# A change to a kernel

A Trainium2 kernel in raw Bass. Each change is traced through the code before it is run; then its result is given, and at the end why.

## The inputs

From the reference program:

~~~python
D_MODEL = 1024
BATCH = 1
SEQ = 512
DEPTH = 2
N_A_LAYERS = DEPTH // 2
N_B_LAYERS = DEPTH - N_A_LAYERS
MLSTM_HEADS = 8
MLSTM_QK_DIM = D_MODEL // 2 // MLSTM_HEADS
MLSTM_V_DIM = D_MODEL // MLSTM_HEADS
MLSTM_CHUNK = 64
MLSTM_SPLITS = [MLSTM_HEADS * MLSTM_QK_DIM, MLSTM_HEADS * MLSTM_QK_DIM, MLSTM_HEADS * MLSTM_V_DIM,
                MLSTM_HEADS * MLSTM_V_DIM, MLSTM_HEADS, MLSTM_HEADS]
MLSTM_IN = sum(MLSTM_SPLITS)
FOX_HEADS = 16
FOX_HEAD_DIM = D_MODEL // FOX_HEADS
FOX_BLOCK = 128
D_FF = 2816
CONV_WIDTH = 3
EPS = 1e-6
GRID_W = 64
CTX_LEN = 256
CHUNK = 128
A_GROUPS = 4
A_W = D_MODEL // 2
A_GROUP_DIM = A_W // A_GROUPS
B_HEAD_DIM = 64
B_W = D_MODEL // 2
B_HEADS = B_W // B_HEAD_DIM
WIN_H = 8
WIN_W = 16
MIX_IN = 2 * A_W + 3 * B_W
MIX_OUT = A_W + B_W
CONV_K = 31
CONV_W = D_MODEL
FFN = 4 * D_MODEL
N_EVEN = (DEPTH + 1) // 2
N_ODD = DEPTH // 2
NEG = -1e30
_drawn_inputs = setup_inputs
def setup_inputs(seed=0):
    out = dict(first_inputs(seed))
    for name, value in second_inputs(seed + 1).items():
        if name != "x":
            out[name + "_2"] = value
    return out
def setup_inputs(seed=0):
    import zlib
    import numpy as np
    out = dict(_drawn_inputs(seed))
    spreads = {}
    factors = {'ctx_2': 7.063,
     'c_ctx_2': 3.069,
     'norm_g_2': 3.366,
     'ln_v_g_2': 8.0,
     'b_sp_2': 7.914,
     'rpb_2': 64.0,
     'b_pw1_2': 35.934,
     'b_dw_2': 26.412,
     'ln_c_g_2': 41.724,
     'ln_c_b_2': 64.0,
     'b_pw2_2': 64.0}
    for name, (base, spread) in spreads.items():
        noise = np.random.default_rng([zlib.crc32(name.encode()), seed]).standard_normal(out[name].shape)
        drawn = base * np.exp(spread * noise) if base else spread * noise
        out[name] = __import__('jax').numpy.asarray(drawn.astype(out[name].dtype))
    for name, factor in factors.items():
        out[name] = (out[name] * factor).astype(out[name].dtype)
    return out
~~~

## The kernel

This version passes the check below. Parts that the changes do not touch are left out, as marked.

~~~python
from contextlib import ExitStack
import concourse.bass as bass
from concourse import mybir
ALU = mybir.AluOpType
ACT = mybir.ActivationFunctionType
AX = mybir.AxisListType
F32 = mybir.dt.float32
F32R = mybir.dt.float32r
P = 128
T = 512
TB = T // P
D = 1024
DT = D // P
# ... lines 14 to 36 left out
ROW = {}
# ... lines 38 to 45 left out
    for name, count in VECTORS:
# ... lines 47 to 57 left out
FOX_HEADS = 16
# ... lines 59 to 63 left out
        for part, n in enumerate((8, 8, 6)):
# ... lines 65 to 67 left out
        for part in range(4):
# ... lines 69 to 88 left out
NORM = {name: i for i, name in enumerate(NORMS)}
LAST_BANKS = {name: i + 1 for i, name in enumerate(("m_out", "f0_down2", "x_out", "n_out", "s0_down3", "p_2", "s1_down3"))}
# ... lines 91 to 94 left out
def build(nc, a, out, consts):
    plan, chunks = linear_plan()
    with ExitStack() as ctx:
        arena = ctx.enter_context(nc.sbuf_tensor("arena", [P, 212736 // 4], F32))
        origin = 16512
        def at(name, offset, shape, dt=F32):
            return nc.alloc_sbuf_tensor_at(name, shape, dt, offset=origin + offset)
        def sem(name):
            return ctx.enter_context(nc.semaphore(name))
        K = 1024
        HP = 64
        X = at("X", 0, [P, DT, T])
        Y = at("Y", 16 * K, [P, DT, T])
# ... lines 108 to 117 left out
        VT = at("VT", 184 * K + 512, [P, VBLOCKS * P])
        S = at("S", 188 * K, [P, 4, T])
# ... lines 120 to 130 left out
        ident = small("ident", [P, P])
# ... lines 132 to 144 left out
        mx = small("mx", [P, 4, 4])
        rsum = small("rsum", [P, 4, 4])
# ... lines 147 to 156 left out
        tok = small("tok", [P, 48])
# ... lines 158 to 160 left out
        gate_w = [[at(f"gw{i}_{part}", base + 2 * K * j, [P, DT, width], F32R if j else F32)
# ... lines 162 to 166 left out
        mrows = at("mrows", 128 * K, [P, 7, T])
        o_tm = at("o_tm", 16 * K, [P, TB, D])
        mL = at("mL", 188 * K, [P, 2, 1280])
        mN = at("mN", 198 * K, [P, T])
        xK = at("xK", 112 * K, [P, DT, T])
# ... lines 172 to 182 stand in the diff
        g_tm = at("g_tm", 24 * K, [P, TB, 512])
        nK = at("nK", 112 * K, [P, 4, T])
        nV = at("nV", 120 * K, [P, TB, 512])
        cK = at("cK", 128 * K, [P, 4, CTX])
        cV = at("cV", 132 * K, [P, 2, 512])
# ... lines 188 to 195 left out
        sel = at("sel", 112 * K, [P, 2, 16 * HP])
# ... lines 197 to 201 left out
        M = ctx.enter_context(nc.psum_tensor("M", [P, 4, 512], F32))
# ... lines 203 to 205 left out
        chunk_used = sem("chunk_used")
# ... lines 207 to 255 left out
        fx = {k: sem(f"fx_{k}") for k in ("bc", "n0", "s", "m", "e", "p", "t", "pt", "o", "y")}
        na = {k: sem(f"na_{k}") for k in ("s", "m", "e", "p", "t", "pt", "o", "y")}
# ... lines 258 to 263 left out
        done = sem("done")
# ... lines 265 to 268 left out
        def wait_read(eng, name, g):
            n = group_of(name, g)
            eng.wait_ge(pair_read[n % 2], n // 2 + 1)
        def wait_all_read(eng, name):
            last = plan[name]["groups"] - 1
            wait_read(eng, name, last - 1)
            wait_read(eng, name, last)
        first_use = lambda name, g: group_of(name, g) // 2
        used_after = lambda name: 4 + 2 * group_of(name, plan[name]["groups"])
# ... lines 278 to 280 left out
        def fill_act(act, name, ready, shift, after, n=T, after_upper=None, tiles=range(DT)):
            if after:
                act.wait_ge(chunk_used, after)
            for t in tiles:
                if t == KC and after_upper:
                    act.wait_ge(chunk_used, after_upper)
# ... lines 287 to 292 left out
        def fill_dve(dve, name, produce, shift, after, n=T, after_upper=None):
            def low(t):
                if t == KC and after_upper:
                    dve.wait_ge(chunk_used, after_upper)
# ... lines 297 to 303 left out
            if after:
                dve.wait_ge(chunk_used, after)
# ... lines 306 to 312 left out
        def squares_act(act, name, src, stage):
            st = plan[stage]
            first = 8 * NORM[name]
            def evacuate(i, p, g):
                if not in_last(stage, g):
                    wait_read(act, stage, g)
                for m in range(2):
# ... lines 320 to 324 left out
                    if first + m - 1 > 0:
                        act.wait_ge(n_ss, g * 2 + (first + m - 1))
# ... lines 327 to 337 left out
        def norm_act(act, name, src, ready, blocks=TB):
# ... lines 339 to 345 left out
            act.activation(root[:, 0:n], M[:, 0, 0:n], ACT.Ln, bias=eps[:, 0:1], scale=1.0 / D).then_inc(n_sd, 1)
            act.wait_ge(n_sd, i + 1)
            act.activation(root[:, 0:n], root[:, 0:n], ACT.Exp, scale=-0.5).then_inc(n_row, 1)
        def unscaled_act(act, name, source, weight, after):
            first = 8 * NORM[name]
            for t in range(DT):
                act.wait_ge(x_ready, RESIDS[source] + t + 1)
                act.wait_ge(n_ss, first + t - 1)
                act.activation(SQ[:, t % 2, :], X[:, t, :], ACT.Square).then_inc(n_sq, 1)
                if t == 0:
                    act.wait_ge(chunk_used, after)
# ... lines 357 to 369 left out
        def pre_dve(dve, name, src, gain, shift, after, blocks=TB):
# ... lines 371 to 374 left out
        def residual_dve(dve, name, gain, between=None):
# ... lines 376 to 380 left out
            for t in range(DT):
                if t >= 4:
                    dve.wait_ge(x_ready, b + t - 3)
                dve.scalar_tensor_tensor(S[:, t % 4, :], Y[:, t, :], gain(t), row, ALU.mult, ALU.mult).then_inc(r_t, 1)
# ... lines 385 to 389 left out
        def split_hi(act, chunk):
            j = chunk % SLOTS
            act.wait_ge(raw_landed[j], 32 * (chunk // SLOTS + 1))
            act.wait_ge(chunk_used, chunk + 1)
            act.activation(w_hi[:, j, :], raw[:, j, :], ACT.Copy).then_inc(hi_done, 1)
# ... lines 395 to 398 left out
        def group_steps(eng, name, split, evacuate, spare=None):
            for g in range(plan[name]["groups"]):
                n = group_of(name, g)
                last = name in LAST_BANKS and g == plan[name]["groups"] - 1
# ... lines 403 to 408 left out
                if evacuate:
                    if not last:
                        eng.wait_ge(chunk_used, 2 * n + 6)
# ... lines 412 to 415 left out
        def last_bank_wait(eng, name, g, m):
            if m == 0:
                eng.wait_ge(bank_done, LAST_BANKS[name])
            else:
                eng.wait_ge(chunk_used, 2 * group_of(name, g) + 6)
# ... lines 421 to 426 left out
        def gate_weights_act(act, n):
            act.wait_ge(g_dma, 32 if n == 0 else 48)
            act.activation(gate_w[n][1][:], gate_w[n][0][:], ACT.Copy).then_inc(g_hi, 1)
# ... lines 430 to 432 left out
        def ffn1_act(act, layer):
# ... lines 434 to 436 left out
            for part in range(3):
                def up(i, p, g):
                    u = g + (base + 8 * part)
                    act.wait_ge(hid_l, g + (base + 8 * part) + 1)
                    for h in range(2):
# ... lines 442 to 446 left out
                        act.activation(S[:, h, :], SQ[:, h, :], ACT.Identity, bias=VT[:, ds(t + cb, 1)],
                                       scale=VT[:, ds(t + (cw + 88), 1)]).then_inc(f_a, 1)
# ... lines 449 to 451 left out
                    act.activation(hid_hi[:, ds(g, 1), :], S[:, 3:4, :], ACT.Copy).then_inc(hid_h, 1)
# ... lines 453 to 464 left out
                def down(i, p, g):
                    act.activation(two(Y, g), G[:, 2 * p:2 * p + 2, :], ACT.Copy).then_inc(pair_read[p], 1)
                groups(act, f"f{layer}_down{part}", split_hi,
                       (down, None, squares_act(act, f"fpost{layer}", Y, f"f{layer}_down2"))[part])
        def ffn1_dve(dve, link, layer, spare=None):
            base = HIDDEN[f"f{layer}"]
            cw = ROW["ffn_conv_w"] + 132 * layer
            for part in range(3):
# ... lines 473 to 515 left out
                if layer == 1 and part == 2:
                    dve.wait_ge(mod_ok, 2)
                    pre_dve(dve, "ctx", ct, lambda t: cgain[:, t:t + 1], lambda t: cmod[:, t:t + 1],
                            used_after("f1_up2"), 2)
                groups(dve, f"f{layer}_down{part}", split_lo, down if part else None, spare)
        MOD_UNITS = [(layer, block, quarter) for layer in range(2) for block in range(12) for quarter in range(4)]
        def mod_loads(pool, first, end):
            for n in range(first, end):
# ... lines 524 to 529 left out
        def modulation_steps(dve, link, layer):
            first = 48 * layer
            for n in range(first, first + 48):
                _, block, quarter = MOD_UNITS[n]
                sums = [(0, mod_acc)] + ([(8, ctx_acc)] if layer == 0 and block < 4 else [])
                cols = slice(block * 512, block * 512 + 512)
# ... lines 536 to 547 left out
                            one = dve.scalar_tensor_tensor(acc[:, cols], w, c, acc[:, cols], ALU.mult, ALU.add)
                        if kk == 0 or i < len(sums) - 1:
                            link(one)
                    if i == len(sums) - 1:
                        one.then_inc(mod_used, 1)
                yield
# ... lines 554 to 560 stand in the diff
            pool.wait_ge(setup_p, 3)
            for c in range(0, P, 32):
                pool.dma_start(rp[:, c:c + 31], a["rpb_2"].rearrange("a h r c -> (a h r) c")).then_inc(rp_dma, 16)
            for q in range(5):
                if q >= 2:
                    pool.wait_ge(tb_b, 2 * q - 2)
                pool.dma_start(sel[:, q % 2, :], consts["sel"][:, q * 16 * HP:(q + 1) * 16 * HP]
# ... lines 568 to 573 left out
        def mod_columns(pe, layer, first, end):
            if first == 0:
                pe.wait_ge(mod_used, 48 * layer + 48)
            for j in range(first, end):
                src = mod_acc[:, j * P:j * P + P] if j < 48 else ctx_acc[:, (j - 48) * P:(j - 48) * P + P]
                mm = pe.matmul(M[:, 3, j:j + 1], src, ones[:, 0:1], start=(j == 0), stop=(j >= 47),
                               skip_group_check=True)
# ... lines 581 to 608 left out
        def mlstm_pe(pe, linear, linear_units, gate_rows, from_h, squares_behind):
# ... lines 610 to 618 left out
            def row(h):
                if h:
                    pe.wait_ge(ml["p"], 4 * h - 1)
                pe.matmul(M[:, 0, :], ident[0:8, h:h + 1].to_broadcast([8, P]), root[0:8, :], start=True,
                          stop=True).then_inc(ml["bc"], 1)
            def score(h, s, bank, col):
                hs = slice(HP * (h % 2), HP * (h % 2) + HP)
                return pe.matmul(M[:, bank, col:col + T - s * P], mK[hs, h // 2, s * P:s * P + P],
                                 mQ[hs, h // 2, s * P:T], start=(col == 0), stop=True, skip_group_check=True)
            def values(h):
                pe.wait_ge(ml["p"], 4 * h + 4)
                if h:
                    pe.wait_ge(ml["y"], h)
                wait_read(pe, f"m_v{h // 2}", 0)
                for b in range(TB):
                    for s in range(b + 1):
                        mm = pe.matmul(M[:, 2 + b // 2, (b % 2) * (P + 1):(b % 2 + 1) * (P + 1)],
                                       m_part(h, s)[:, (b - s) * P:(b - s) * P + P], mV[:, s, h, :],
                                       start=(b % 2 == 0 and s == 0), stop=(b % 2 == 1 and s == b),
                                       skip_group_check=True)
                mm.then_inc(ml["num"], 1)
            def turn(t, bank):
                pe.wait_ge(ml["y"], t + 1)
                for b in range(TB):
                    mm = pe.transpose(bank[:, b * P:b * P + P], o_tm[:, b, t * P:t * P + P], ident[:])
                mm.then_inc(ml["t"], 1)
# ... lines 645 to 669 left out
            work = woven()
            for h in range(8):
                units = iter([True] * WOVEN_UNITS[h])
                def unit():
                    if next(units, False):
                        next(work)
# ... lines 676 to 705 left out
        def mlstm_act(act):
            def evacuations(name):
                g = int(name[3])
                if name[2] == "q":
                    def out(i, p, _):
                        act.activation(two(mQ, g), G[:, 2 * p:2 * p + 2, :], ACT.Copy,
                                       scale=0.125).then_inc(pair_read[p], 1)
                elif name[2] == "k":
                    def out(i, p, _):
                        act.activation(two(mK, g), G[:, 2 * p:2 * p + 2, :], ACT.Copy).then_inc(pair_read[p], 1)
                elif name[2] == "v":
                    def out(i, p, _):
# ... lines 718 to 720 left out
                        for b in range(TB):
                            one = act.activation(mV[:, b, 2 * g:2 * g + 2, 0:P],
                                                 tokens_out(p)[:, b].rearrange("p (h n) -> p h n", h=2), ACT.Copy,
                                                 scale=token_root[:, b:b + 1])
# ... lines 725 to 738 left out
            act.activation(log_T[:], M[:, 1, 0:TB], ACT.Copy).then_inc(log_c, 1)
            act.wait_ge(log_c, 1)
            act.activation(token_root[:], log_T[:], ACT.Exp, scale=-0.5).then_inc(log_c, 1)
            act.wait_ge(row_d, 1)
            act.activation(mrows[0:8, 2, :], mrows[0:8, 2, :], ACT.Exp).then_inc(row_a, 1)
            act.wait_ge(row_a, 1)
            act.activation(mrows[0:8, 2, :], mrows[0:8, 2, :], ACT.Ln, bias=1.0).then_inc(row_a, 1)
            finish(keys)
            act.wait_ge(row_c, 1)
            act.activation(mrows[0:8, 2, :], mrows[0:8, 2, :], ACT.Exp, scale=-1.0).then_inc(row_c, 1)
            for name in MIX_FIRST[2:]:
                finish(evacuations(name))
            def decays(h):
# ... lines 752 to 755 left out
                for s in range(TB):
                    part, bias = m_part(h, s), gates_T[:, 0, s, h:h + 1]
                    one = act.activation(part[:, 0:P], mN[:, s * P:s * P + P], ACT.Exp, bias=bias)
                    if s < 3:
                        one = act.activation(part[:, P:T - s * P], M[:, 0, (s + 1) * P:T], ACT.Exp, bias=bias,
                                             scale=-1.0)
                    one.then_inc(ml["e"], 1)
            def squares(h):
                act.wait_ge(ml["num"], h + 1)
                act.wait_ge(ml["den"], h + 1)
                for b in range(TB):
                    one = act.activation(m_part(h, 0)[:, b * P:b * P + P],
                                         M[:, 2 + b // 2, (b % 2) * (P + 1):(b % 2) * (P + 1) + P], ACT.Square,
                                         accum_out=stat[:, h, b:b + 1])
                one.then_inc(ml["ss"], 1)
            def factor(h):
                act.wait_ge(ml["z"], h + 1)
                act.activation(n3[:, h, :], n2[:, h, :], ACT.Ln, scale=1.0 / P).then_inc(ml["f"], 1)
                act.wait_ge(ml["f"], 2 * h + 1)
                act.activation(n3[:, h, :], n3[:, h, :], ACT.Exp, scale=-0.5).then_inc(ml["f"], 1)
# ... lines 776 to 778 left out
            work = woven()
# ... lines 780 to 797 left out
        def turned(t):
            return G[:, t % 4, :] if t < 6 else M[:, t - 6, :]
        def fill_turned(act, tiles):
            for t in tiles:
                act.wait_ge(chunk_used, used_after("m_o3"))
                act.wait_ge(ml["t"], t + 1)
                act.activation(H_hi[:, t, :], turned(t), ACT.Copy, scale=vt("mlstm_norm", t)).then_inc(h_hi, 1)
# ... lines 805 to 809 left out
        def mlstm_dve(dve, link, spare):
# ... lines 811 to 846 left out
            def masked(h):
                dve.wait_ge(ml["bc"], h + 1)
                if h:
                    dve.wait_ge(ml["e"], 4 * h)
                dve.tensor_tensor(mN[:].rearrange("p (b n) -> p b n", b=4),
                                  mask_st[:].unsqueeze(1).to_broadcast([P, TB, P]),
                                  M[:, 0, :].rearrange("p (b n) -> p b n", b=4), ALU.subtract).then_inc(ml["n1"], 1)
# ... lines 854 to 860 left out
            def denominators(h):
# ... lines 862 to 864 left out
                least = gates_T[:, 1, :, h].rearrange("p (a b) -> p a b", a=2)
                link(dve.scalar_tensor_tensor(d2, den, -1.0, least, ALU.mult, ALU.max))
# ... lines 867 to 872 left out
            def output(h):
                dve.wait_ge(ml["f"], 2 * h + 2)
                wait_read(dve, f"m_o{h // 2}", 0)
                for b in range(TB):
                    y = o_tm[:, b, h * P:h * P + P]
                    one = dve.scalar_tensor_tensor(y, M[:, 2 + b // 2, (b % 2) * (P + 1):(b % 2) * (P + 1) + P],
                                                   n3[:, h, b:b + 1], y, ALU.mult, ALU.mult)
                one.then_inc(ml["y"], 1)
# ... lines 881 to 883 left out
            work = woven()
            for h in range(8):
# ... lines 886 to 889 left out
                if h < 7:
                    masked(h + 1)
                else:
                    low_turned(dve, range(0, 6))
                if h == 5:
                    next(work)
                denominators(h)
                if h < 7:
                    next(work)
                output(h)
                if h < 4:
                    next(work)
# ... lines 902 to 944 stand in the diff
                for part in range(2):
                    mm = pe.matmul(M[:, 3, :], chosen, x_row[:, part, :], start=(part == 0), stop=(part == 1))
                mm.then_inc(fx["bc"], 1)
# ... lines 948 to 953 stand in the diff
            work = woven()
# ... lines 955 to 988 stand in the diff
                h_ready_wait(act, "pre1", t)
                act.activation(H_hi[:, t, :], S[:, t % 4, :], ACT.Copy).then_inc(h_hi, 1)
            def evacuations(name):
                g = int(name[3])
                if name[2] == "q":
                    def out(i, p, _):
                        if g == 0:
                            act.wait_ge(row_c, 5)
                        act.activation(two(xQ, g), G[:, 2 * p:2 * p + 2, :], ACT.Copy,
                                       scale=0.125).then_inc(pair_read[p], 1)
                else:
                    def out(i, p, _):
                        act.activation(two(Y, g), G[:, 2 * p:2 * p + 2, :], ACT.Tanh,
                                       scale=0.5).then_inc(pair_read[p], 1)
# ... lines 1003 to 1008 left out
            act.activation(rows[0:16, 2, :], rows[0:16, 2, :], ACT.Exp).then_inc(row_a, 1)
            act.wait_ge(row_a, 3)
            act.activation(rows[0:16, 6, :], rows[0:16, 2, :], ACT.Ln, bias=1.0).then_inc(row_a, 1)
# ... lines 1012 to 1014 left out
            act.activation(x_row[:, 0, :], rows[0:16, 4, :], ACT.Copy, scale=-1.0).then_inc(row_c, 1)
            next(keys)
            next(keys)
            act.wait_ge(chunk_used, used_after("kv_k") - 1)
            for t in range(KC):
                high(t)
            next(keys)
            act.wait_ge(chunk_used, used_after("kv_k"))
# ... lines 1023 to 1073 stand in the diff
            def produce(t):
                if t >= KC:
                    dve.wait_ge(h_lo, FILL["pre1"] + t - 3)
                dve.scalar_tensor_tensor(S[:, t % 4, :], X[:, t, :], vt("norm_mix_pre", 8 + t), root, ALU.mult,
                                         ALU.mult).then_inc(h_ready, 1)
            def low(t):
                dve.wait_ge(h_hi, FILL["pre1"] + t + 1)
                dve.tensor_tensor(H_lo[:, t, :], S[:, t % 4, :], H_hi[:, t, :], ALU.subtract).then_inc(h_lo, 1)
            def keys_out(i, p, g):
                dve.tensor_tensor(two(xK, g), G[:, 2 * p:2 * p + 2, :], root.unsqueeze(1).to_broadcast([P, 2, T]),
# ... lines 1084 to 1091 left out
            dve.tensor_copy(sel_x[:], ident[0:16, 0:16])
# ... lines 1093 to 1104 left out
            dve.scalar_tensor_tensor(x_row[:, 1, :], rows[0:16, 4, :], -1.0, x_row[:, 0, :], ALU.mult,
# ... lines 1106 to 1109 left out
            for t in range(KC):
                produce(t)
            for t in range(KC):
                low(t)
                produce(t + KC)
            next(lows)
# ... lines 1116 to 1184 stand in the diff
            load_stage("c_k", cols(w_in, 1536))
            load_stage("c_v", cols(w_in, 2048))
            load_stage("n_u", cols(w_in, 0))
            load_stage("n_g", cols(w_in, 512))
            load_stage("n_v", cols(w_in, 2048))
            for g in range(2):
                for k, first in (("q", 1024), ("k", 1536)):
                    load_stage(f"n_{k}{g}", cols(w_in, first + GC * g))
# ... lines 1193 to 1203 left out
            sp.dma_start(out_v, x_tm[:]).then_inc(done, 16)
            sp.wait_ge(done, 16)
        def bias_rows_pe(pe):
            pe.wait_ge(rp_dma, 64)
            pe.transpose(M[:, 2, 0:120], rp[:], ident[0:120, 0:120]).then_inc(tb_t, 1)
        def bias_pe(pe):
            pe.wait_ge(tb_r, 8)
            wait_all_read(pe, "c_v")
            for u in range(10):
# ... lines 1213 to 1216 left out
                for c in range(8):
                    for a in range(2):
                        mm = pe.matmul(G[HP * a:HP * a + HP, u % 4, HP * c:HP * c + HP],
                                       sel[:, u // 2 % 2, HP * (8 * (u % 2) + c):HP * (8 * (u % 2) + c) + HP],
                                       rm[:, a, :, :].rearrange("p h r -> p (h r)"), start=(c == 0), stop=(c == 7),
                                       skip_group_check=True)
                mm.then_inc(tb_b, 1)
        def bias_rows_act(act):
            act.wait_ge(tb_t, 1)
            t = M[:, 2, 0:120].rearrange("p (h r) -> p h r", r=15)
            for r in range(8):
                rs = slice(32 * (r % 4), 32 * (r % 4) + 32)
                act.activation(rm[rs, r // 4], t[rs, :, 7 - r:15 - r], ACT.Copy).then_inc(tb_r, 1)
        def bias_act(act, u):
            act.wait_ge(tb_b, u + 1)
            act.activation(tbias[:, :, u, :].rearrange("p h (r c) -> p h r c", r=8),
                           G[:, u % 4, :].rearrange("p (c h r) -> p h r c", c=8, h=8), ACT.Copy).then_inc(tb_e, 1)
        def gating_turns(pe):
            pe.wait_ge(wsp_dma, 16)
            for g in range(4):
                mm = pe.transpose(M[:, 2, g * P:g * P + P], S[:, 0, g * P:g * P + P], ident[:])
# ... lines 1238 to 1241 left out
        def gating_sums(pe):
            pe.wait_ge(sg_n, 1)
            pe.wait_ge(nv_c, 2)
            for g in range(4):
                for b in range(TB):
                    mm = pe.matmul(M[:, g, b * P:b * P + P], g_tm[:, b, g * P:g * P + P], S[:, 1, g * P:g * P + P],
                                   start=(b == 0), stop=(b == 3), skip_group_check=True)
# ... lines 1249 to 1266 left out
        def gating_products(dve, link):
            dve.wait_ge(sg_b, 1)
            for g in range(4):
                dve.wait_ge(sg_m, g + 1)
                link(dve.scalar_tensor_tensor(S[:, 2 + g % 2, :].rearrange("p (b n) -> p b n", b=4),
                                              M[:, g, :].rearrange("p (b n) -> p b n", b=4), vt("ln_v_g_2", g),
# ... lines 1273 to 1278 stand in the diff
        NEAR_CTX = (CTX, 0, 0, 0)
        NEAR_LOCAL = ((HP, CTX), (CTX, T), (CTX, T), (CTX, T - HP))
        NEAR_ALL = ((HP, T), (0, T), (0, T), (0, T - HP))
        def near_by(step, each):
            done = NEAR_AHEAD + sum(1 for k in range(8 * NEAR_GROUPS - NEAR_AHEAD)
                                    if 4 * (k // 4) + UNIT_AT[k % 4] <= step)
            return sum((done >= 8 * m + 4) + (each - 1) * (done >= 8 * m + 8) for m in range(NEAR_GROUPS))
        def near_pe(pe, linear, linear_units, from_h, squares_behind):
            even = from_h("even")
            def scores(h, b):
                n, hs = 4 * h + b, slice(HP * (h % 2), HP * (h % 2) + HP)
                if b == 0 and h % 4 == 0:
                    wait_read(pe, f"n_q{h // 4}", 0)
                    wait_read(pe, f"n_k{h // 4}", 0)
                if n >= 2:
                    pe.wait_ge(na["m"], n - 1)
                first, end = NEAR_KEYS[b]
                query = nQ[hs, h // 2, b * P:b * P + P]
                pe.matmul(M[:, b % 2, NEAR_CTX[b]:NEAR_CTX[b] + CTX], query, cK[hs, h // 2, :], start=True, stop=False,
                          skip_group_check=True)
                pe.matmul(M[:, b % 2, slice(*NEAR_LOCAL[b])], query, nK[hs, h // 2, first:end], start=False, stop=True,
                          skip_group_check=True).then_inc(na["s"], 1)
            def turn(h, b):
                n = 4 * h + b
                if n:
                    pe.wait_ge(na["pt"], n)
                pe.wait_ge(na["p"], n + 1)
                for s in range(4):
                    col = (s + 2 * (b == 0)) % 4 * P
                    mm = pe.transpose(M[:, 2, s * P:s * P + P], nL[:, b, col:col + P], ident[:])
                mm.then_inc(na["t"], 1)
            def values(h):
                pe.wait_ge(na["pt"], 4 * h + 4)
                if h:
                    pe.wait_ge(na["y"], h)
                hs, probs, out_ps = slice(HP * h, HP * h + HP), nPT[h % 2], M[0:HP, 3, :]
                def add(value, prob, first, end, start=False, stop=False):
                    return pe.matmul(out_ps[:, first:end], value, prob[:, first:end], start=start, stop=stop,
                                     skip_group_check=True)
                add(cV[:, 0, hs], probs[:, 0, :], 0, T, start=True)
                add(cV[:, 1, hs], probs[:, 1, :], 0, T)
                add(nV[:, 3, hs], probs[:, 2, :], 0, P)
                for b in range(3):
                    add(nV[:, b, hs], probs[:, 3, :], b * P, b * P + P)
                    add(nV[:, b, hs], probs[:, 2, :], b * P + P, b * P + 2 * P)
                add(nV[:, 3, hs], probs[:, 3, :], 3 * P, T, stop=True).then_inc(na["o"], 1)
# ... lines 1325 to 1346 left out
            work = woven()
# ... lines 1348 to 1353 left out
            outs = linear_units("n_out", H_hi, H_lo, need=from_h("mix"), behind=squares_behind("mlp0"), every=1)
# ... lines 1355 to 1377 left out
        def near_act(act):
# ... lines 1379 to 1399 left out
            def exps(h, b):
                part = nL[:, b, slice(*NEAR_ALL[b])]
                act.wait_ge(na["m"], 4 * h + b + 1)
                act.activation(part, part, ACT.Exp, bias=mx[:, b, 1:2], scale=-1.0,
                               accum_out=rsum[:, b, 0:1]).then_inc(na["e"], 1)
            def turned(h, b):
                if b == 0 and h >= 2:
                    act.wait_ge(na["o"], h - 1)
                act.wait_ge(na["t"], 4 * h + b + 1)
                act.activation(nPT[h % 2][:, :, b * P:b * P + P], M[:, 2, :].rearrange("p (s n) -> p s n", n=P),
                               ACT.Copy).then_inc(na["pt"], 1)
            def mixed(t):
                if t < 4:
                    act.wait_ge(sg_y, 4)
                else:
                    act.wait_ge(na["y"], 2 * t - 6)
                act.activation(H_hi[:, t, :], Y[:, t, :], ACT.Copy).then_inc(h_hi, 1)
# ... lines 1417 to 1420 left out
            act.activation(S[:, 1, :], M[:, 2, :], ACT.Copy).then_inc(sg_w, 1)
            act.wait_ge(sg_bc, 1)
            act.activation(nB[:], M[:, 1, :], ACT.Copy).then_inc(sg_b, 1)
            groups(act, "n_v", split_hi, values_out)
            act.wait_ge(sg_v, 1)
            act.activation(bn[:, :, 1:2], bn[:, :, 1:2], ACT.Ln, bias=eps[:, 0:1]).then_inc(sg_r, 1)
            act.wait_ge(sg_r, 1)
            act.activation(bn[:, :, 1:2], bn[:, :, 1:2], ACT.Exp, scale=-0.5).then_inc(sg_r, 1)
            finish(evacuations("n_q0"))
            for g in range(2):
                act.wait_ge(nv_t, g + 1)
                act.activation(nV[:, :, g * GC:g * GC + GC],
                               M[:, 2 * g:2 * g + 2, :].rearrange("p a (b n) -> p (a b) n", b=2),
                               ACT.Copy).then_inc(nv_c, 1)
# ... lines 1435 to 1438 left out
            work, taken = woven(), 0
# ... lines 1440 to 1470 left out
            def logits(h, b):
                ctx_cols, local = slice(NEAR_CTX[b], NEAR_CTX[b] + CTX), slice(*NEAR_LOCAL[b])
                bias = tbias[:, h].rearrange("p u k -> p (u k)")[:, NEAR_BIAS[b][0]:NEAR_BIAS[b][1]]
                dve.wait_ge(na["s"], 4 * h + b + 1)
                if h:
                    dve.wait_ge(na["t"], 4 * (h - 1) + b + 1)
                dve.memset(tok[:, 32 + b:33 + b], 0.0)
                link(dve.tensor_tensor_reduce(nL[:, b, ctx_cols], M[:, b % 2, ctx_cols], nZ[:], -1.0, 3.0e38, ALU.add, ALU.min,
                                              mx[:, b, 0:1]))
                dve.memset(tok[:, 36 + b:37 + b], 0.0)
                dve.tensor_tensor_reduce(nL[:, b, local], M[:, b % 2, local], bias, -1.0, mx[:, b, 0:1], ALU.add,
                                         ALU.min, mx[:, b, 1:2]).then_inc(na["m"], 1)
            def scaled(h, b):
                part = nL[:, b, slice(*NEAR_ALL[b])]
                dve.wait_ge(na["e"], 4 * h + b + 1)
                link(dve.reciprocal(rsum[:, b, 2:3], rsum[:, b, 0:1]))
                dve.tensor_scalar(part, part, rsum[:, b, 2:3], None, ALU.mult).then_inc(na["p"], 1)
            def output(h):
                dve.wait_ge(na["o"], h + 1)
                dve.tensor_copy(Y[HP * (h % 2):HP * (h % 2) + HP, 4 + h // 2, :].rearrange("p (r q c) -> p r q c", r=8, q=4),
                                M[0:HP, 3, :].rearrange("p (q r c) -> p r q c", r=8, q=4)).then_inc(na["y"], 1)
            def mixed(t):
                dve.wait_ge(h_hi, FILL["mix"] + t + 1)
                dve.tensor_tensor(H_lo[:, t, :], Y[:, t, :], H_hi[:, t, :], ALU.subtract).then_inc(h_lo, 1)
# ... lines 1495 to 1520 left out
        def add_to_x(dve, name, mod, first, behind=None, spare=None):
# ... lines 1522 to 2125 left out
def finish(steps):
    for _ in steps:
        pass
class Chain:
    def __init__(self, engine, semaphore):
        self.engine, self.semaphore, self.n = engine, semaphore, 0
# ... lines 2132 to 2177 left out
~~~

## The check

Each version is built for the chip and then run in the instruction-level simulator with its race detector on. The run must end, and the outputs must be finite and agree with the reference within bounds. A version can fail by a data race, a semaphore race, a deadlock, NaN or inf, wrong values, a read of memory that it has not written, or a refusal by the build. The simulator fills memory that was never written with NaN and refuses most reads of bytes that still belong to an earlier tile.

## Change 1, to the kernel above

~~~diff
--- before.py
+++ after.py
@@ -172,11 +172,11 @@
         xV = at("xV", 128 * K, [P, TB, D])
         xQ = at("xQ", 144 * K, [P, DT, T])
         rows = at("rows", 144 * K, [P, 8, T])
-        xPT = [at(f"xPT{e}", (160 + 8 * e) * K, [P, TB, T]) for e in range(2)]
-        xN0 = at("xN0", 176 * K + 128, [P, 2, T])
-        xN1 = at("xN1", 180 * K + 128, [P, 2, T])
-        xL = at("xL", 188 * K, [P, TB, T])
-        x_row = at("x_row", 196 * K, [16, 2, T], F32R)
+        xL = at("xL", 160 * K, [P, 2, 10 * P])
+        x_row = at("x_row", 172 * K, [16, 2, T], F32R)
+        xN0 = at("xN0", 176 * K + 128, [P, 4, T])
+        xN1 = [at("xN1_0", 170 * K, [P, T]), at("xN1_1", 200 * K, [P, T])]
+        xPT = at("xPT", 188 * K, [P, 24 * P])
         ctx_tm = at("ctx_tm", 144 * K, [P, 2, D])
         ct = at("ct", 152 * K, [P, DT, CTX])
         ct_sq = at("ct_sq", 160 * K, [P, 2, CTX])
@@ -554,7 +554,7 @@
         def pool_mod(pool):
             pool.wait_ge(h_lo, FILL["pre0"] + 8)
             mod_loads(pool, 0, 48)
-            pool.wait_ge(fx["y"], FOX_HEADS)
+            pool.wait_ge(fx["y"], FOX_HEADS // 2)
             pool.dma_start(ctx_tm[:], a["ctx_2"].rearrange("a (b p) d -> p (a b) d", p=P)).then_inc(ctx_dma, 16)
             pool.wait_ge(chunk_used, used_after("f1_down2"))
             pool.memset(rp[:], NEG).then_inc(setup_p, 1)
@@ -902,43 +902,60 @@
             finish(work)
             low_turned(dve, range(6, 8))
         FOX_AHEAD = 4
-        UNIT_AT = (0, 0, 1, 2)
+        FOX_PAIRS = FOX_HEADS // 2
+        FOX_STEPS = TB * FOX_PAIRS
+        WOVEN_STEPS = (8 * 7 - FOX_AHEAD) // 2
+        xl_at = [0, P, 3 * P, 6 * P]
         def units_by(step):
-            return FOX_AHEAD + sum(1 for k in range(8 * 7 - FOX_AHEAD) if 4 * (k // 4) + UNIT_AT[k % 4] <= step)
+            return min(FOX_AHEAD + 2 * (step + 1), 8 * 7)
         def evacuated_by(step, each):
-            done = units_by(step)
+            done = units_by(step) if step >= 0 else FOX_AHEAD
             return sum((done >= 8 * m + 4) + (each - 1) * (done >= 8 * m + 8) for m in range(7))
+        def probs(e, b):
+            return xL[:, e, xl_at[b]:xl_at[b] + (b + 1) * P]
+        def turned_probs(e, b):
+            first, pitch = (b * P, 4 * P) if e == 0 else (16 * P - 4 * P * b, 5 * P)
+            return xPT[:, first:first + (b + 1) * pitch].rearrange("p (s m) -> p s m", m=pitch)[:, :, 0:P]
+        def key_probs(e, s):
+            first = 5 * P * s if e == 0 else 5 * P * (3 - s) + (s + 1) * P
+            return xPT[:, first:first + T - s * P]
         def fox_pe(pe, linear, linear_units, from_h, squares_behind):
-            def scores(h, b):
-                n, hs = 4 * h + b, slice(HP * (h % 2), HP * (h % 2) + HP)
-                if b == 0 and h % 4 == 0:
-                    wait_read(pe, f"x_q{h // 4}", 0)
-                if n >= 2:
-                    pe.wait_ge(fx["m"], n - 1)
-                pe.matmul(M[:, b % 2, 0:(b + 1) * P], xQ[hs, h // 2, b * P:b * P + P], xK[hs, h // 2, 0:(b + 1) * P],
-                          start=True, stop=True).then_inc(fx["s"], 1)
-            def turn(h, b):
-                n = 4 * h + b
+            def scores(n):
+                q, b = n // TB, n % TB
+                if b == 0 and q % 2 == 0:
+                    wait_read(pe, f"x_q{q // 2}", 0)
                 if n:
-                    pe.wait_ge(fx["pt"], n)
-                pe.wait_ge(fx["p"], n + 1)
+                    pe.wait_ge(fx["m"], 2 * n)
+                for e in range(2):
+                    hs = slice(HP * e, HP * e + HP)
+                    mm = pe.matmul(M[:, e, 0:(b + 1) * P], xQ[hs, q, b * P:b * P + P], xK[hs, q, 0:(b + 1) * P],
+                                   start=True, stop=True)
+                mm.then_inc(fx["s"], 1)
+            def turn(n, e):
+                b = n % TB
+                if 2 * n + e:
+                    pe.wait_ge(fx["pt"], 2 * n + e)
+                pe.wait_ge(fx["p"], 2 * n + e + 1)
                 for s in range(b + 1):
-                    mm = pe.transpose(M[:, 2, s * P:s * P + P], xL[:, b, s * P:s * P + P], ident[:])
+                    place = s if e == 0 else b - s
+                    mm = pe.transpose(M[:, 2, place * P:place * P + P], probs(e, b)[:, s * P:s * P + P], ident[:])
                 mm.then_inc(fx["t"], 1)
-            def values(h):
-                pe.wait_ge(fx["pt"], 4 * h + 4)
-                pe.wait_ge(fx["n0"], min(h + 3, FOX_HEADS))
-                if h:
-                    pe.wait_ge(fx["y"], h)
+            def values(q):
+                pe.wait_ge(fx["pt"], 8 * q + 8)
+                pe.wait_ge(fx["n0"], min(2 * q + 4, FOX_HEADS))
+                if q:
+                    pe.wait_ge(fx["y"], q)
                 for s in range(TB):
-                    mm = pe.matmul(M[0:HP, 3, s * P:T], xV[:, s, HP * h:HP * h + HP], xPT[h % 2][:, s, s * P:T],
-                                   start=(s == 0), stop=(s == TB - 1), skip_group_check=True)
+                    for e in range(2):
+                        h = 2 * q + e
+                        mm = pe.matmul(M[HP * e:HP * e + HP, 3, s * P:T], xV[:, s, HP * h:HP * h + HP], key_probs(e, s),
+                                       start=(s == 0), stop=(s == TB - 1), skip_group_check=True)
                 mm.then_inc(fx["o"], 1)
             def row(h):
                 if h == 0:
                     pe.wait_ge(row_c, 5)
-                elif h >= 3:
-                    pe.wait_ge(fx["y"], h - 2)
+                elif h // 2 >= 3:
+                    pe.wait_ge(fx["y"], h // 2 - 2)
                 if h:
                     pe.wait_ge(fx["n0"], h)
                 chosen = sel_x[:, h:h + 1].to_broadcast([16, P])
@@ -948,6 +965,7 @@
             linear("kv_k", H_hi, H_lo, need=from_h("kv"))
             row(0)
             linear("x_q0", H_hi, H_lo, need=from_h("pre1"))
+            row(1)
             def woven():
                 for name in FOX_STAGES[1:]:
                     yield from linear_units(name, H_hi, H_lo, need=from_h("pre1"), every=1)
@@ -955,34 +973,37 @@
             next(work)
             next(work)
             wait_all_read(pe, "kv_k")
-            scores(0, 0)
+            scores(0)
             next(work)
             next(work)
             outs = linear_units("x_out", H_hi, H_lo, need=from_h("fox"), behind=squares_behind("post1"), every=1)
-            for h in range(FOX_HEADS):
-                for b in range(TB):
-                    if b == 3:
-                        turn(h, 0)
-                    elif h:
-                        turn(h - 1, b + 1)
-                    if b < 3:
-                        scores(h, b + 1)
-                    elif h < FOX_HEADS - 1:
-                        scores(h + 1, 0)
-                    if b == 1 and h < FOX_HEADS - 1:
-                        row(h + 1)
-                    if b == 3 and h:
-                        values(h - 1)
-                    if h < 13:
-                        for _ in range(UNIT_AT.count(b)):
-                            next(work)
-                    elif h > 13 and b < 3:
+            def unit(n):
+                if n < WOVEN_STEPS:
+                    next(work)
+            for n in range(FOX_STEPS):
+                q, b = n // TB, n % TB
+                if n == WOVEN_STEPS:
+                    finish(work)
+                unit(n)
+                if b == 2 and q:
+                    values(q - 1)
+                if n >= 2:
+                    turn(n - 2, 0)
+                unit(n)
+                if n >= 28:
+                    next(outs)
+                if n >= 2:
+                    turn(n - 2, 1)
+                if b < 2 and q < FOX_PAIRS - 1:
+                    row(2 * (q + 1) + b)
+                if n < FOX_STEPS - 1:
+                    scores(n + 1)
+            for n in (FOX_STEPS - 2, FOX_STEPS - 1):
+                for e in range(2):
+                    turn(n, e)
+                    if n < FOX_STEPS - 1:
                         next(outs)
-                if h == 12:
-                    finish(work)
-            for b in range(1, TB):
-                turn(FOX_HEADS - 1, b)
-            values(FOX_HEADS - 1)
+            values(FOX_PAIRS - 1)
             finish(outs)
         def fox_act(act):
             def high(t):
@@ -1023,51 +1044,55 @@
             for t in range(KC, DT):
                 high(t)
             finish(keys)
-            def exps(h, b):
-                act.wait_ge(fx["m"], 4 * h + b + 1)
-                act.activation(xL[:, b, 0:(b + 1) * P], xL[:, b, 0:(b + 1) * P], ACT.Exp, bias=mx[:, b, 1:2],
-                               scale=-1.0, accum_out=rsum[:, b, 0:1]).then_inc(fx["e"], 1)
-            def turned(h, b):
-                if b == 0 and h >= 2:
-                    act.wait_ge(fx["o"], h - 1)
-                act.wait_ge(fx["t"], 4 * h + b + 1)
-                act.activation(xPT[h % 2][:, 0:b + 1, b * P:b * P + P],
-                               M[:, 2, 0:(b + 1) * P].rearrange("p (s n) -> p s n", n=P),
+            def exps(n, e):
+                b = n % TB
+                act.wait_ge(fx["m"], 2 * n + e + 1)
+                act.activation(probs(e, b), probs(e, b), ACT.Exp, bias=mx[:, b, 2 * e + 1:2 * e + 2], scale=-1.0,
+                               accum_out=rsum[:, b, 2 * e:2 * e + 1]).then_inc(fx["e"], 1)
+            def turned(n, e):
+                q, b = n // TB, n % TB
+                if b == 0 and q:
+                    act.wait_ge(fx["o"], q)
+                act.wait_ge(fx["t"], 2 * n + e + 1)
+                act.activation(turned_probs(e, b), M[:, 2, 0:(b + 1) * P].rearrange("p (s n) -> p s n", n=P),
                                ACT.Copy).then_inc(fx["pt"], 1)
             def row(h):
                 act.wait_ge(fx["bc"], h + 1)
-                act.activation(xN0[:, h % 2, :], M[:, 3, :], ACT.Copy).then_inc(fx["n0"], 1)
+                act.activation(xN0[:, h % 4, :], M[:, 3, :], ACT.Copy).then_inc(fx["n0"], 1)
             def mixed(t):
-                act.wait_ge(fx["y"], 2 * t + 2)
+                act.wait_ge(fx["y"], t + 1)
                 act.activation(H_hi[:, t, :], Y[:, t, :], ACT.Copy).then_inc(h_hi, 1)
             act.preload_act_table_set(EXP_TANH)
             row(0)
             finish(evacuations("x_q0"))
+            row(1)
             def woven():
                 for name in FOX_STAGES[1:]:
                     yield from evacuations(name)
             work, taken = woven(), 0
-            for h in range(FOX_HEADS):
-                for b in range(TB):
-                    exps(h, b)
-                    if b == 3:
-                        turned(h, 0)
-                    elif h:
-                        turned(h - 1, b + 1)
-                    if b == 2 and h < FOX_HEADS - 1:
-                        row(h + 1)
-                    for _ in range(evacuated_by(4 * h + b - 1, 3) - taken):
-                        next(work)
-                        taken += 1
-                    n = 4 * h + b - 4 * 13 - 1
-                    if 0 <= n < 6:
-                        if n == 0:
-                            act.wait_ge(chunk_used, used_after("x_g3"))
-                        mixed(n)
-            finish(work)
+            for n in range(FOX_STEPS):
+                q, b = n // TB, n % TB
+                exps(n, 0)
+                if n >= 2:
+                    turned(n - 2, 0)
+                exps(n, 1)
+                if n >= 2:
+                    turned(n - 2, 1)
+                if b < 2 and q < FOX_PAIRS - 1:
+                    row(2 * (q + 1) + b)
+                for _ in range(evacuated_by(n - 1, 3) - taken):
+                    next(work)
+                    taken += 1
+                if n == WOVEN_STEPS:
+                    finish(work)
+                    act.wait_ge(chunk_used, used_after("x_g3"))
+                for t in {26: (0, 1), 27: (2, 3), 28: (4,), 29: (5,)}.get(n, ()):
+                    mixed(t)
+            for e in range(2):
+                turned(FOX_STEPS - 2, e)
             mixed(6)
-            for b in range(1, TB):
-                turned(FOX_HEADS - 1, b)
+            for e in range(2):
+                turned(FOX_STEPS - 1, e)
             mixed(7)
             act.preload_act_table_set(LN_EXP)
         def fox_dve(dve, link):
@@ -1116,69 +1141,70 @@
             for t in range(KC, DT):
                 low(t)
             finish(lows)
-            def logits(h, b):
-                n, e = b * P, h % 2
-                dve.wait_ge(fx["s"], 4 * h + b + 1)
-                if h:
-                    dve.wait_ge(fx["t"], 4 * (h - 1) + b + 1)
-                dve.memset(tok[:, 32 + b:33 + b], 0.0)
-                least = 3.0e38
+            def logits(n, e):
+                q, b = n // TB, n % TB
+                h, first = 2 * q + e, b * P
+                out, least = probs(e, b), 3.0e38
+                dve.wait_ge(fx["s"], n + 1)
+                if q:
+                    dve.wait_ge(fx["t"], 2 * (n - TB) + e + 1)
+                dve.memset(tok[:, 16 + 4 * e + b:17 + 4 * e + b], 0.0)
                 if b:
-                    link(dve.tensor_tensor_reduce(xL[:, b, 0:n], M[:, b % 2, 0:n], xN0[:, e, 0:n], -1.0, least, ALU.add,
-                                                  ALU.min, mx[:, b, 0:1]))
-                    dve.memset(tok[:, 36 + b:37 + b], 0.0)
-                    least = mx[:, b, 0:1]
-                dve.tensor_tensor_reduce(xL[:, b, n:n + P], M[:, b % 2, n:n + P], xN1[:, e, n:n + P], -1.0, least,
-                                         ALU.add, ALU.min, mx[:, b, 1:2]).then_inc(fx["m"], 1)
-            def scaled(h, b):
-                dve.wait_ge(fx["e"], 4 * h + b + 1)
-                link(dve.reciprocal(rsum[:, b, 2:3], rsum[:, b, 0:1]))
-                part = xL[:, b, 0:(b + 1) * P]
-                dve.tensor_scalar(part, part, rsum[:, b, 2:3], None, ALU.mult).then_inc(fx["p"], 1)
+                    link(dve.tensor_tensor_reduce(out[:, 0:first], M[:, e, 0:first], xN0[:, h % 4, 0:first], -1.0, least,
+                                                  ALU.add, ALU.min, mx[:, b, 2 * e:2 * e + 1]))
+                    dve.memset(tok[:, 24 + 4 * e + b:25 + 4 * e + b], 0.0)
+                    least = mx[:, b, 2 * e:2 * e + 1]
+                dve.tensor_tensor_reduce(out[:, first:first + P], M[:, e, first:first + P], xN1[e][:, first:first + P],
+                                         -1.0, least, ALU.add, ALU.min, mx[:, b, 2 * e + 1:2 * e + 2]).then_inc(fx["m"], 1)
+            def scaled(n, e):
+                b = n % TB
+                dve.wait_ge(fx["e"], 2 * n + e + 1)
+                link(dve.reciprocal(rsum[:, b, 2 * e + 1:2 * e + 2], rsum[:, b, 2 * e:2 * e + 1]))
+                dve.tensor_scalar(probs(e, b), probs(e, b), rsum[:, b, 2 * e + 1:2 * e + 2], None,
+                                  ALU.mult).then_inc(fx["p"], 1)
             def masked(h):
                 dve.wait_ge(fx["n0"], h + 1)
-                link(dve.tensor_tensor(xN1[:, h % 2, :].rearrange("p (b n) -> p b n", b=4),
-                                       xN0[:, h % 2, :].rearrange("p (b n) -> p b n", b=4),
+                link(dve.tensor_tensor(xN1[h % 2][:].rearrange("p (b n) -> p b n", b=4),
+                                       xN0[:, h % 4, :].rearrange("p (b n) -> p b n", b=4),
                                        mask_ts[:].unsqueeze(1).to_broadcast([P, TB, P]), ALU.add))
-            def output(h):
-                dve.wait_ge(fx["o"], h + 1)
-                if h % 4 == 0:
-                    wait_read(dve, f"x_g{h // 4}", 0)
-                y = Y[HP * (h % 2):HP * (h % 2) + HP, h // 2, :]
-                dve.scalar_tensor_tensor(y, y, 1.0, M[0:HP, 3, :], ALU.add, ALU.mult).then_inc(fx["y"], 1)
+            def output(q):
+                dve.wait_ge(fx["o"], q + 1)
+                if q % 2 == 0:
+                    wait_read(dve, f"x_g{q // 2}", 0)
+                dve.scalar_tensor_tensor(Y[:, q, :], Y[:, q, :], 1.0, M[:, 3, :], ALU.add, ALU.mult).then_inc(fx["y"], 1)
             def mixed(t):
                 dve.wait_ge(h_hi, FILL["fox"] + t + 1)
                 dve.tensor_tensor(H_lo[:, t, :], Y[:, t, :], H_hi[:, t, :], ALU.subtract).then_inc(h_lo, 1)
             masked(0)
             finish(group_steps(dve, "x_q0", split_lo, None))
+            masked(1)
             def woven():
                 for name in FOX_STAGES[1:]:
                     yield from group_steps(dve, name, split_lo, None)
             work, taken = woven(), 0
-            for h in range(FOX_HEADS):
-                for b in range(TB):
-                    if b >= 2:
-                        scaled(h, b - 2)
-                    elif h:
-                        scaled(h - 1, b + 2)
-                    logits(h, b)
-                    if b == 0 and h >= 2:
-                        output(h - 2)
-                    if b == 3 and h < FOX_HEADS - 1:
-                        masked(h + 1)
-                    for _ in range(evacuated_by(4 * h + b - 3, 2) - taken):
-                        next(work)
-                        taken += 1
-                    n = 4 * h + b - 4 * 13 - 2
-                    if 0 <= n < 6:
-                        mixed(n)
-            finish(work)
-            last = FOX_HEADS - 1
-            output(last - 1)
-            scaled(last, 2)
-            scaled(last, 3)
+            for n in range(FOX_STEPS):
+                q, b = n // TB, n % TB
+                for e in range(2):
+                    logits(n, e)
+                if n:
+                    for e in range(2):
+                        scaled(n - 1, e)
+                if b == 2 and q:
+                    output(q - 1)
+                if b == 3 and q < FOX_PAIRS - 1:
+                    masked(2 * q + 2)
+                    masked(2 * q + 3)
+                for _ in range(evacuated_by(n - 2, 2) - taken):
+                    next(work)
+                    taken += 1
+                if n == WOVEN_STEPS + 1:
+                    finish(work)
+                for t in {27: (0, 1), 28: (2, 3), 29: (4,), 30: (5,)}.get(n, ()):
+                    mixed(t)
+            for e in range(2):
+                scaled(FOX_STEPS - 1, e)
             mixed(6)
-            output(last)
+            output(FOX_PAIRS - 1)
             mixed(7)
         def second_loads(sp, load_stage, cols, pairs):
             w_in = a["w_in_2"][0]
@@ -1273,6 +1299,7 @@
                                               nB[:, g * P:g * P + P].unsqueeze(1).to_broadcast([P, 4, P]),
                                               ALU.mult, ALU.add))
                 dve.tensor_tensor(Y[:, g, :], S[:, 2 + g % 2, :], Y[:, g, :], ALU.mult).then_inc(sg_y, 1)
+        UNIT_AT = (0, 0, 1, 2)
         NEAR_AHEAD, NEAR_GROUPS = 2, 2
         NEAR_KEYS = ((0, 192), (64, 320), (192, 448), (320, 512))
         NEAR_BIAS = ((0, 192), (192, 448), (192, 448), (448, 640))
~~~

### Trace

1. Inventory, in diff order.
   - Buffers: `xL` becomes [P,2,1280] at 160K, `x_row` moves to 172K, `xN0` has four slots, `xN1` is two tiles at 170K and 200K, and `xPT` is one 12 KiB tile at 188K.
   - `pool_mod`: waits `fx["y"]` at 8 instead of 16.
   - Constants and index helpers: `FOX_STEPS` = 32, `WOVEN_STEPS` = 26, `probs`, `turned_probs`, `key_probs`.
   - `fox_pe`: heads go in pairs; scores use M banks 0 and 1, turns bank 2, rows and values bank 3.
   - `fox_act`: exps, turned, row and mixed are renumbered.
   - `fox_dve`: logits, scaled, masked, output and mixed are renumbered; `tok` columns 16 to 31.
   - `UNIT_AT` moves down beside the near code.

2. Space. `xL` is 2·1280·4 = 10 KiB, 160K to 170K. `xN1_0` takes 170K to 172K and `x_row` 172K to 176K. `xN0` takes 176K+128 to 184K+128, below `VT` at 184K+512. `xPT` is 24·128·4 = 12 KiB, 188K to 200K, and `xN1_1` ends at 202K. The new tiles do not overlap one another. `S` (188K to 196K) lies under `xPT`, but the `S` reads in `high` and `low` precede the first `turned`: the chain exps, `fx["p"]`, `fx["t"]` starts after them in the ACT and DVE programs. What lives at 200K, and the lines for the small tiles, are left out.

3. Do the two heads collide inside `xPT`? For e=0, `turned_probs` places (s,b) at block 4s+b, and `key_probs` reads 5s+(b−s) = 4s+b. The blocks are 0,1,2,3,5,6,7,10,11,15. For e=1, `place = b - s` starts from 16−4b with pitch 5, giving 16+b−5s; the read gives 5(3−s)+(s+1)+(b−s), the same number. The blocks are 16,17,18,19,12,13,14,8,9,4. The sets are disjoint and the largest slice ends at 4+4·5 = 24, so the layout is sound.

4. Scores and logits. `scores(n)` overwrites banks 0 and 1 after `fx["m"]` reaches 2n, which covers both logits of step n−1. Logits overwrite `probs(e,b)` after `fx["t"]` ≥ 2(n−4)+e+1, the transpose of the same slot one pair earlier. That transpose follows `scaled` and so `exps`, so the `mx` and `rsum` columns are free too. Columns 2e and 2e+1 of `mx` and `rsum` differ between the heads.

5. Deadlock, by hand. At PE step n, `turn(n-2,0)` needs `scaled(n-2,0)`, done at DVE step n−1 after logits(n−1), whose scores were issued at PE step n−2. `turn(n-2,1)` needs `turned(n-2,0)`, which ACT reaches after `exps(n,0)`; that needs scores(n), issued at PE step n−1. `values(q-1)` at step 4q+2 needs `turned(4q-1,1)`, from ACT step 4q+1. ACT's `turned` for b=0 needs `fx["o"]` ≥ q, and `values(q-1)` comes before `turn(4q,0)` in PE order. No cycle shows in these lines.

6. Reuse of `xN0[:, h % 4, :]`. ACT's `row(2q+2+b)` at step 4q+b overwrites the slot of head 2q−2+b. By then `exps(4q+b,0)` has waited for a logits of pair q, which follows every logits of pair q−1 on DVE. Covered.

7. Bank 3 is shared by `row(h)` (PE writes, ACT copies to `xN0`) and `values(q)` (PE writes, DVE reads in `output`). First direction: may a row overwrite a values result that has not been read? `row(2q+2)` is issued at step 4q; the last values issued before is `values(q-2)`, at step 4q−2. The row waits `fx["y"]` ≥ h//2−2 = q−1, which is `output(q-2)`. Closed.

8. Second direction: may `values` overwrite a row that ACT has not copied? `values(q)` waits `pe.wait_ge(fx["n0"], min(2 * q + 4, FOX_HEADS))`. Take `values(0)`, issued at step 6 (q=1, b=2). Rows issued before it are row(0), row(1), rows 2 and 3 at steps 0 and 1, and rows 4 and 5 at steps 4 and 5. The last copy is the sixth increment of `fx["n0"]`, but the wait asks for 4. `row(5)` itself waits for 5, so only the copy of row 5 is open. The removed code asked for min(h+3,16) after row(h+1), exactly the last row issued; the new count is two short.

9. Does another wait cover ACT's copy of row 5?
   - `values(0)` also waits `fx["pt"]` ≥ 8, which is `turned(3,1)`. ACT step 5 runs `exps(5,0)`, `turned(3,0)`, `exps(5,1)`, `turned(3,1)`, and only then `row(5)`. The eighth increment comes before the copy.
   - `scores(6)`, issued just before, waits `fx["m"]` ≥ 12, logits of step 5. Those do not read row 5; `masked(5)` runs at DVE step 7.
   - `unit(6)` could wait on ACT's splits. At ACT step 5 `evacuated_by(4,3)`: `units_by(4)` = 14, giving 3+1 = 4. At step 4, `units_by(3)` = 12 also gives 4. So ACT takes no work item at step 5. Its next items come at step 6, after `turned(4,0)` and `turned(4,1)`, which need turns that PE issues after `values(0)`. `unit(6)` therefore cannot depend on any work item that ACT takes after `row(5)` without hanging.
   
   No path orders the copy before the matmuls.

10. What happens then. ACT's copy `activation(xN0[:, h % 4, :], M[:, 3, :], ACT.Copy)` reads all of bank 3 straight after `turned(3,1)` has raised `fx["pt"]` to 8, and that same increment frees PE to write M[0:HP,3] and M[HP:2·HP,3] with `start=True`. The Trainium skill's PSUM page states that TensorE writing and ScalarE reading one bank and quadrant at once is a collision that the hardware does not arbitrate. Later pairs repeat it: `values(5)` at step 26 waits for 14 while `row(15)` is the sixteenth.

11. Remaining places. `output` writes Y over all 128 partitions from M[:,3], matching the two 64-partition values halves. There are eight `fx["y"]` increments, matching `pool_mod` at `FOX_HEADS // 2` and `mixed(t)` at t+1. ACT's `mixed(5)` at step 29 needs `output(5)` from DVE step 26. `UNIT_AT` is defined before the calls of `near_by`.

12. Weighing. Layout, deadlock and semaphore totals hold on the printed lines. The `fx["n0"]` threshold in `values` leaves the copy of the newest row unordered against the next values matmuls on bank 3, first at `values(0)`. A race detector should see it on any schedule, before a wrong `xN0` could reach the output. The forecast is a data race.

Verdict before the run: it fails with a data race (chance of passing: 4 in 100).

### Result

The version failed with a data race.

~~~text
PsumBankConflict: PSUM bank conflict (core 0): PE WRITE(M) and the earlier Activation READ(M) both use PSUM bank 7, partitions 0-31, and nothing orders them: the earlier instruction is Activation instruction #535 and engine PE is only synchronized with Activation instructions through #534.
Prior Instruction I-15702 : ACT Activation wait:S[fx_bc]>=6 out=[dt.float32@xN0_114_set+512:[[2048, 128], [1, 512]]] in=[dt.float32@M_set+1536:[[2048, 128], [1, 512]], 0, 1, 0] func=ActivationFunctionType.Copy  update:S[fx_n0]++1
Current Instruction I-5717 :  PE Matmult wait:S[fx_n0]>=4 out=[dt.float32@M_set+1536:[[2048, 64], [1, 512]]] in=[dt.float32@xPT_117_set:[[3072, 128], [1, 512]], dt.float32@xV_109_set:[[4096, 128], [1, 64]]] start_tensor_calc=True stop_tensor_calc=False tile_size=(128, 64) tile_position=(0, 0) 
~~~

## Trying a fix

Step 8 already found this fault, and step 9 closed the other paths. In the message, Activation #535 waits `fx_bc` >= 6, so it is the copy of row 5. The PE matmul that waits `fx_n0` >= 4 is the first of `values(0)`, and it needs 6.

~~~diff
--- before.py
+++ after.py
@@ -943,5 +943,5 @@
             def values(q):
                 pe.wait_ge(fx["pt"], 8 * q + 8)
-                pe.wait_ge(fx["n0"], min(2 * q + 4, FOX_HEADS))
+                pe.wait_ge(fx["n0"], min(2 * q + 6, FOX_HEADS))
                 if q:
                     pe.wait_ge(fx["y"], q)
~~~

`values(q)` is issued at step 4q+6, after rows 0 to 2q+5, so 2q+6 counts the newest copy; from q=5 the cap of 16 holds. ACT reaches row 5 in its step 5, before any turn that PE issues after `values(0)`, so no cycle arises. What remains is a fault hidden by the first: the left-out users of 160K to 176K and 200K, the `tok` columns, or earlier readers of M bank 1. These keep a moderate risk. Chance of passing: 82 in 100.

The patched version passed the check.

The run confirms that the higher count removes the conflict, and it brought up none of the risks that the forecast named; it was not made on a chip. The patch cures the fault and adds no more order than needed. It gives up only the overlap of the newest row copy with the next values matmuls, which was the fault, and keeps the head pairs. "`values(q)` is issued at step 4q+6" fails for q = 7: `values(FOX_PAIRS - 1)` comes after the loop. The forecast's hidden risks rested on left-out lines.

## Why change 1 failed

A matmul that overwrites a PSUM bank has to be ordered after the earlier copies out of the quadrants of that bank that it writes. Here that takes a count that includes the newest copy, because an increment before that copy says nothing of it and no other wait covers it.

Before the change `min(h + 3, FOX_HEADS)` did so: `values(h)` was issued after `row(h + 2)`, the copy number h+3.

A chip would be exposed too (not run). The Trainium skill's PSUM page, and not only the checker, says a TensorE write against a ScalarE read of one bank and quadrant is not arbitrated; it raises `PSUM_COLLISION`, and reads mostly return wrong data.

The trace in hindsight. The forecast of a data race was right. Steps 8 and 9 decided it: the first by its count of rows before `values(0)`, the second by ruling out `fx["pt"]`, `fx["m"]` and the woven units as a hidden order.

One detail of step 8 is false: in the removed code `values(h)`, with its wait for h+3, was issued after `row(h + 2)`, not after row(h+1). The loop's h, at which `values(h - 1)` follows `row(h + 1)`, was mixed with the function's h. The conclusion that the old count was exact stands.

The pass of the patched version agrees with steps 3 to 7 on layout, waits and deadlock, in the simulator only. What lies at 200K rested on left-out lines, as step 2 said.

To carry over. When a loop is regrouped so that more copies out of a shared PSUM bank are issued before the next writer, recount at each trip of that writer how many copies are already issued, and see that its wait, or another order, covers the last of them.
